# A change to a kernel

A Trainium2 kernel in raw Bass. Each change is traced through the code before it is run; then its result is given, and at the end why.

## The inputs

From the reference program:

~~~python
D_MODEL = 1024
BATCH = 1
SEQ = 256
DEPTH = 2
POOL_WINDOWS = (2, 4, 8, 16)
POOL_GROUP = 128
POOL_WIDTH = POOL_GROUP * len(POOL_WINDOWS)
ATTN_HEADS = 8
HEAD_DIM = 64
ATTN_WIDTH = ATTN_HEADS * HEAD_DIM
MOBA_BLOCK = 256
MOBA_TOPK = 3
Q_CHUNK = 64
RNN_BLOCKS = 10
RNN_BLOCK = 128
RNN_WIDTH = RNN_BLOCKS * RNN_BLOCK
RNN_CONV = 4
RG_C = 8.0
D_FF = 2816
FFN_CONV = 3
EPS = 1e-6
NEG_INF = -1e30
N_EVEN = (DEPTH + 1) // 2
N_ODD = DEPTH // 2
PLE_DIM = 256
Q_BLOCK = 128
MLA_HEADS = 8
MLA_Q_RANK = 256
MLA_KV_RANK = 128
MLA_NOPE = 64
MLA_ROPE = 32
MLA_V = 64
ROPE_THETA = 10000.0
DIFF_HEADS = 4
DIFF_QK = 64
DIFF_V = 128
WIN_HEADS = 8
WIN_KV_HEADS = 2
WIN_GROUP = WIN_HEADS // WIN_KV_HEADS
WIN_HEAD_DIM = 64
WINDOW = 128
N_ALIBI = DIFF_HEADS + WIN_HEADS
N_BRANCH = 3
BRANCH_WIDTH = 512
CONV_WIDTH = 3
IN_COLS = sum(IN_SPLITS)
_drawn_inputs = setup_inputs
def setup_inputs(seed=0):
    out = dict(first_inputs(seed))
    for name, value in second_inputs(seed + 1).items():
        if name != "x":
            out[name + "_2"] = value
    return out
def setup_inputs(seed=0):
    import zlib
    import numpy as np
    out = dict(_drawn_inputs(seed))
    spreads = {}
    factors = {'pa_q_gain': 4.505,
     'pa_k_gain': 4.939,
     'rg_b_a': 8.0,
     'rg_b_x': 8.0,
     'ffn_conv_b': 3.988,
     'g_q_lora_2': 8.0,
     'g_kv_lora_2': 8.0,
     'g_mla_q_2': 8.0,
     'g_mla_k_2': 8.0,
     'g_diff_q_2': 3.311,
     'g_diff_k_2': 3.445,
     'lam_q1_2': 9.197,
     'lam_q2_2': 8.0,
     'lam_k2_2': 5.05,
     'g_diff_out_2': 3.131,
     'g_win_q_2': 8.0,
     'g_win_k_2': 8.0,
     'conv_b_2': 5.702,
     'g_ple_2': 2.692,
     'g_ple_in_2': 7.198}
    for name, (base, spread) in spreads.items():
        noise = np.random.default_rng([zlib.crc32(name.encode()), seed]).standard_normal(out[name].shape)
        drawn = base * np.exp(spread * noise) if base else spread * noise
        out[name] = jnp.asarray(drawn.astype(out[name].dtype))
    for name, factor in factors.items():
        out[name] = (out[name] * factor).astype(out[name].dtype)
    return out
~~~

## The kernel

This version passes the check below. Parts that the changes do not touch are left out, as marked.

~~~python
from contextlib import ExitStack
import concourse.bass as bass
from concourse import mybir
ALU = mybir.AluOpType
ACT = mybir.ActivationFunctionType
AX = mybir.AxisListType
F32 = mybir.dt.float32
F32R = mybir.dt.float32r
I32 = mybir.dt.int32
P = 128
S = 256
D = 1024
DT = D // P
# ... lines 14 to 19 left out
LAM0 = (0.8 - 0.6 * 2.718281828459045 ** (-0.3 * 0), 0.8 - 0.6 * 2.718281828459045 ** (-0.3 * 1))
# ... lines 21 to 25 left out
STAGES = ("pa", "ffn0", "rg", "ffn1", "hy0", "hf0", "ple0", "hy1", "hf1", "ple1")
UNITS = {"pa": 12, "ffn": 33, "rg": 15, "hy": 35, "hf": 33, "ple": 5}
GAIN = {"pa": "norm_mix0", "ffn0": "norm_ffn0", "rg": "norm_mix1", "ffn1": "norm_ffn1", "hy0": "g_mix0", "hf0": "g_ffn0",
# ... lines 29 to 34 left out
def kind(stage):
    return stage.rstrip("01") if stage != "pa" else "pa"
# ... lines 37 to 55 left out
def build(nc, W, XT, CON, CON0, VEC, PW, RW, PE_T, POSR, POSC, LAM, OUT, stages=STAGES):
# ... lines 57 to 59 left out
    with ExitStack() as ctx:
# ... lines 61 to 64 left out
        bank = [ctx.enter_context(nc.psum_tensor(f"bank{i}", [P, 512], F32)) for i in range(8)]
# ... lines 66 to 72 left out
        crs = sb("crs", [P, 3, S])
# ... lines 74 to 77 left out
        h_hi = sb("h_hi", [P, DT, S], F32R)
# ... lines 79 to 81 left out
        pe_hi = sb("pe_hi", [P, 2 * S], F32R)
        pe_lo = sb("pe_lo", [P, 2 * S], F32R)
        con = sb("con", [P, con_w])
        vec = sb("vec", [P, vec_w])
        wide = sb("wide", [P, 24, S])
# ... lines 87 to 91 left out
        geo = sb("geo", [P, 4, S])
# ... lines 93 to 96 left out
        sums = sb("sums", [P, 24, 2])
# ... lines 98 to 102 left out
        posf, half_sin = lg[:, 1, 0:S], lg[:, 1, S:2 * S]
# ... lines 104 to 106 left out
        lamt = small[:, 11:21]
# ... lines 108 to 117 left out
        def v_(name, j=0, w=1):
            a, _ = vec_at[name]
            return vec[:, a + j:a + j + w]
        def pair(t, j):
            return t[:, 2 * j:2 * j + 2, :].rearrange("p a n -> p (a n)")
        names = """con_in x_in vec_in pos_in pa_in pool_in rg_in pe_in out_done
            setup geo_trig geo_ready lam_exp rgc_act rgc_ready
            hi_done lo_done w_used
            x_up sq_ready sq_sum st_done rms_done rinv_done hhi_done h_ready scaled
            acc_done br_up mg_up ple_ev h2hi h2_ready
            grp_done in_ev hst_mm krsq hroot hr_ready bc_done qk_done
            cst_done crms cf_done chi c_ready rope_mm rope_done kro_done
            s_done lp_done exp_done pt_done pt_ev pv_done o_ev od_free od_ss od_root
# ... lines 131 to 137 stand in the diff
        def plus(c, i, k):
            return c if i is None else i * k + c
        class Chain:
            def __init__(self, eng, s):
                self.eng, self.s, self.n, self.i, self.k = eng, sems[s], 0, None, 0
            def __call__(self, ins):
                self.n += 1
                ins.then_inc(self.s, 1)
                self.eng.wait_ge(self.s, plus(self.n, self.i, self.k))
# ... lines 147 to 152 left out
        used = [s for s in STAGES if s in stages]
        first = base[used[0]]
        B = {s: base[s] - first for s in used}
        N_UNITS = min(base[used[-1]] + UNITS[kind(used[-1])] - first + 3, n_units - first)
        NORM = {s: i for i, s in enumerate(used)}
# ... lines 158 to 162 left out
        ples = [s for s in used if kind(s) == "ple"]
# ... lines 164 to 171 left out
        def scaled_before(s):
            return sum(SCALED[kind(a)] for a in used[:used.index(s)])
# ... lines 174 to 179 left out
        LAST = {"pa": [11], "ffn": [32], "rg": [14], "hf": [32], "hy": [26, 28, 30, 34], "ple": [0, 4]}
        gemms = [(s, j) for s in used for j in range(len(LAST[kind(s)]))]
        def acc_ready(eng, s, j, b):
            if b < 3:
                eng.wait_ge(sems["acc_done"], 3 * gemms.index((s, j)) + b + 1)
            else:
                eng.wait_ge(sems["w_used"], B[s] + LAST[kind(s)][j] + 1)
        def acc_free(eng, s, j, b):
# ... lines 188 to 194 stand in the diff
                else:
                    eng.wait_ge(sems["x_up"], 4 * NORM[ps] + b + 1)
        PLAN = {
            "pa": dict(groups=8, parts=0, pairs=[4], maps=8, ogroups=2, opairs=2),
            "hy": dict(groups=30, parts=5, pairs=[4, 3, 6], maps=24, ogroups=8, opairs=6)}
# ... lines 200 to 207 left out
        def nsets(s):
            return sum(len(PLAN[kind(a)]["pairs"]) for a in atts[:atts.index(s)])
        def group_ready(eng, s, e):
            ub = B[s]
            if kind(s) == "pa" or e <= 10:
                eng.wait_ge(sems["w_used"], ub + e + 1)
            elif e in (11, 12, 14, 15, 16):
                eng.wait_ge(sems["grp_done"], total(s, "parts") + {11: 1, 12: 2, 14: 3, 15: 4, 16: 5}[e])
            else:
                eng.wait_ge(sems["w_used"], ub + {13: 11, 17: 12}.get(e, e - 5) + 1)
# ... lines 218 to 272 left out
        def _(sp):
            sp.dma_start(vec[:], VEC).then_inc(sems["vec_in"], 16)
            sp.dma_start(x[:], XT).then_inc(sems["x_in"], 16)
            sp.dma_start(raw[:, 0], W[first]).then_inc(raw_in[0], 16)
            sp.dma_start(con[:], CON).then_inc(sems["con_in"], 16)
            sp.dma_start(raw[:, 1], W[first + 1]).then_inc(raw_in[1], 16)
            sp.dma_start(posr, POSR.broadcast_to([P, S]))\
              .then_inc(sems["pos_in"], 16)
            sp.dma_start(posc, POSC).then_inc(sems["pos_in"], 16)
            sp.dma_start(lamv, LAM.broadcast_to([P, 8 * 64])).then_inc(sems["pos_in"], 16)
            if "pa" in used:
                sp.dma_start(pa_con, CON0).then_inc(sems["pa_in"], 16)
                sp.dma_start(wide[:, 13:15].rearrange("p a n -> p (a n)"), PW).then_inc(sems["pool_in"], 16)
# ... lines 286 to 294 stand in the diff
            link = Chain(act, "act_chain")
            def split(n0, i=None):
                act.wait_ge(raw_in[n0 % NRAW], plus(16 * (n0 // NRAW + 1), i, 48))
                if n0 >= NW:
                    act.wait_ge(sems["w_used"], plus(n0 - NW + 1, i, 6))
                nc.scalar.activation(w_hi[:, n0 % NW], raw[:, n0 % NRAW], ACT.Copy).then_inc(sems["hi_done"], 1)
            def after(n, i=None):
                if i is None:
                    while state["split"] <= min(n + 3, N_UNITS - 1):
                        split(state["split"])
# ... lines 305 to 327 stand in the diff
                    .then_inc(sems["rms_done"], 1)
            def ffn(s):
                f, ub, causal = ffs.index(s), B[s], kind(s) == "ffn"
                cols = f"cf{s[-1]}" if causal else f"cg{s[-1]}"
                nt, tap = (4, 2) if causal else (2, 1)
                T = qk[:, 0:4, :]
                c0 = scaled_before(s)
                def taps(t, s0, i):
                    o = vec_at[cols][0] + 4 * (nt * s0 + t)
# ... lines 337 to 339 left out
                def step(s0, i=None):
# ... lines 341 to 372 left out
                    if s0 and s0 != FF_STEPS - 2:
                        act.wait_ge(sems["w_used"], plus(u + 3, i, 6))
                    nc.scalar.activation(pair(y_hi[:, y_slot(s0)], 0), pair(qk, 3), ACT.Copy).then_inc(sems["yhi"], 1)
                    if s0 and late and s0 != FF_STEPS - 2:
                        after(u + 2, i)
                for s0 in range(3):
                    step(s0)
                with act.Fori(0, LOOPED // 2) as i:
                    step(3, i)
                    step(4, i)
# ... lines 383 to 388 stand in the diff
                    group_ready(act, s, e)
                else:
                    act.wait_ge(sems["scaled"], c)
                b = bank[(total(s, "groups") + e) % 2]
                z = b[:, src]
                if len(dst.shape) == 3:
                    z = z.rearrange("p (a n) -> p a n", a=2)
                last = nc.scalar.activation(dst, z, ACT.Copy)
                if square is not None:
                    last = nc.scalar.activation(square, b[:, src], ACT.Square)
                last.then_inc(sems["in_ev"], 1)
            def token_values(s, e, o, src=0, w=256):
                group_ready(act, s, e)
                act.wait_ge(sems["rinv_done"], NORM[s] + 1)
# ... lines 403 to 419 left out
            def turn(s, u):
# ... lines 421 to 423 left out
                if u[0] == "map":
                    nc.scalar.activation(pt[:, u[1] % 2], src, ACT.Copy).then_inc(sems["pt_ev"], 1)
# ... lines 426 to 428 left out
                else:
                    nc.scalar.activation(ot_tiles(s, u[1]), src, ACT.Copy).then_inc(sems["pt_ev"], 1)
# ... lines 431 to 446 left out
            def branch_input(s, p):
                ub = B[s]
                act.wait_ge(sems["pt_ev"], use_no(s, ("pair", p)) + 1)
                if p >= 2:
                    act.wait_ge(sems["w_used"], ub + 25 + p - 1)
# ... lines 452 to 454 left out
            def attention(s, fillers):
                n = PLAN[kind(s)]["maps"]
                for i in range(n + 1):
# ... lines 458 to 470 left out
                    if kind(s) == "hy" and i == 8:
                        act.wait_ge(sems["od_ss"], hys.index(s) + 1)
# ... lines 473 to 476 left out
            def to_h(s, src, j):
                nc.scalar.activation(pair(h_hi, j), pair(src, j), ACT.Copy).then_inc(sems["h2hi"], 1)
            def pa(s):
# ... lines 480 to 490 left out
                for j in range(2):
                    act.wait_ge(sems["pm_done"], j + 1)
                    for t in range(2):
                        last = nc.scalar.activation(hf[:, 2 * j + t], bank[j][:, t * S:(t + 1) * S], ACT.Copy,
                                                    scale=v_("pool_scale", 2 * j + t))
# ... lines 496 to 503 left out
            def rg_constants():
                link(nc.scalar.activation(rgt[:, 0], lamr, ACT.Abs))
                nc.scalar.activation(rgt[:, 1], rgt[:, 0], ACT.Exp, scale=-1.0).then_inc(sems["rgc_act"], 1)
                act.wait_ge(sems["rgc_act"], 1)
                nc.scalar.activation(rgt[:, 2], rgt[:, 1], ACT.Ln, bias=1.0).then_inc(sems["rgc_act"], 1)
            def rg(s):
# ... lines 510 to 512 left out
                def scaled(u):
                    act.wait_ge(sems["scaled"], c0 + RG_SCALED.index(u) + 1)
# ... lines 515 to 529 left out
                for k in range(RG_STEPS):
# ... lines 531 to 535 left out
                    for t in range(2):
                        last = nc.scalar.activation(qk[:, 6 + t], bank[7][:, t * S:(t + 1) * S], ACT.Tanh, bias=hb(t, 6),
                                                    scale=0.5)
# ... lines 539 to 542 left out
                    for t in range(2):
                        last = nc.scalar.activation(qk[:, 8 + t], qk[:, 4 + t], ACT.Tanh, scale=col(cpos, t),
# ... lines 545 to 548 left out
                    nc.scalar.activation(pair(qk, 7), pair(qk, 6), ACT.Sqrt, scale=0.25).then_inc(sems["rsb"], 1)
# ... lines 550 to 554 left out
                            gelu(k + 1)
                        after(at(f"x{k + 1}"))
                    else:
                        gelu(k)
                        after(at("o3"))
# ... lines 560 to 576 stand in the diff
                        act.wait_ge(sems["cst_done"], 2 * L + 2)
                        for j, (dim, w) in enumerate(((256, 0), (128, 1))):
                            nc.scalar.activation(crs[:, j], bank[6][:, j * S:(j + 1) * S], ACT.Sqrt, bias=eps,
                                                 scale=1.0 / dim).then_inc(sems["crms"], 1)
                    evacuate(s, e, pair(qk, e - 2), set_slot(s, e - 2))
                act.wait_ge(sems["cf_done"], L + 1)
                nc.scalar.activation(y_hi[:, 0].rearrange("p a n -> p (a n)"), ot[:, 0], ACT.Copy)
                nc.scalar.activation(y_hi[:, 1, 0], ot[:, 1, 0:S], ACT.Copy).then_inc(sems["chi"], 1)
# ... lines 585 to 597 left out
                nc.scalar.activation(set_slot(s, 6)[:, 0:S], b[:, 0:S], ACT.Square).then_inc(sems["in_ev"], 1)
# ... lines 599 to 607 left out
                nc.scalar.activation(krs[:, 0:S], cq[:, 3], ACT.Square).then_inc(sems["krsq"], 1)
# ... lines 609 to 614 left out
                for b in range(3):
                    g = wide[:, 8 * b:8 * b + 8].rearrange("p a n -> p (a n)")
# ... lines 617 to 624 left out
                    to_h(s, sq, j)
                for n in range(30, 34):
                    after(ub + n)
            def ple(s):
                L, ub = ples.index(s), B[s]
# ... lines 630 to 646 stand in the diff
                norm(s)
                act.wait_ge(sems["pe_in"], 16 * (ffs_hf.index(s) + 1))
                nc.scalar.activation(pe_hi[:], val[:, 0:512], ACT.Copy).then_inc(sems["pehi"], 1)
                ffn(s)
            act.wait_ge(sems["setup"], 1)
            act.wait_ge(sems["vec_in"], 16)
            if "rg" in used:
                rg_constants()
            for s in used:
                k = kind(s)
                if k == "ffn":
                    if s == "ffn0":
                        act.dma_start(wide[:, 0:10].rearrange("p a n -> p (a n)"), RW).then_inc(sems["rg_in"], 16)
                    norm(s)
                    ffn(s)
                else:
                    {"pa": pa, "rg": rg, "hy": hy, "hf": hf_, "ple": ple}[k](s)
        @block.vector
        def _(dve):
# ... lines 666 to 668 left out
            def split(n0, i=None):
                dve.wait_ge(sems["hi_done"], plus(n0 + 1, i, 6))
                V.tensor_tensor(w_lo[:, n0 % NW], raw[:, n0 % NRAW], w_hi[:, n0 % NW].bitcast(F32), ALU.subtract)\
                    .then_inc(sems["lo_done"], 1)
            def after(n, i=None):
                if i is None:
                    while state["split"] <= min(n + 3, N_UNITS - 1):
                        split(state["split"])
                        state["split"] += 1
                else:
                    split(n + 3, i)
            def low(s, j):
                dve.wait_ge(sems["hhi_done"], 4 * NORM[s] + j + 1)
                for t in (2 * j, 2 * j + 1):
                    last = V.scalar_tensor_tensor(out=h_lo[:, t], in0=x[:, t], scalar=v_(GAIN[s], t),
                                                  in1=h_hi[:, t].bitcast(F32), op0=ALU.mult, op1=ALU.subtract)
                last.then_inc(sems["h_ready"], 1)
# ... lines 686 to 709 stand in the diff
                dve.wait_ge(sems["rinv_done"], k + 1)
            def scale(bk, w=2 * S):
                z = bk[:, 0:w].rearrange("p (a n) -> p a n", a=w // S)
                return V.tensor_tensor(z, z, rinv.unsqueeze(1).broadcast_to([P, w // S, S]), ALU.mult)\
                    .then_inc(sems["scaled"], 1)
            def scale_group(s, e):
                group_ready(dve, s, e)
                scale(bank[(total(s, "groups") + e) % 2], S if kind(s) == "hy" and e == 10 else 2 * S)
            def evacuate(s, e, dst):
                group_ready(dve, s, e)
                z = bank[(total(s, "groups") + e) % 2][:].rearrange("p (a n) -> p a n", a=2)
                V.tensor_tensor(dst, z, rinv.unsqueeze(1).broadcast_to([P, 2, S]), ALU.mult).then_inc(sems["in_ev"], 1)
            def update(s, j):
                for b in range(4):
                    acc_ready(dve, s, j, b)
                    V.tensor_tensor(pair(x, b), pair(x, b), bank[b][:], ALU.add).then_inc(sems["x_up"], 1)
                    onward(s, b)
            def ffn(s):
                f, ub, causal = ffs.index(s), B[s], kind(s) == "ffn"
                cols = f"cf{s[-1]}" if causal else f"cg{s[-1]}"
                nt = 4 if causal else 2
                T = qk[:, 0:4, :]
# ... lines 732 to 740 left out
                def step(s0, i=None):
# ... lines 742 to 744 left out
                    dve.wait_ge(sems["w_used"], plus(u + 1, i, 6))
# ... lines 746 to 757 left out
                    dve.wait_ge(sems["w_used"], plus(u + 2, i, 6))
# ... lines 759 to 914 left out
            def rg(s):
                norm(s)
                at = lambda u: B[s] + RG_ORDER.index(u)
                def gate(k):
                    dve.wait_ge(sems["w_used"], at(f"g{k}") + 1)
                    g = qk[:, 2:4] if k % 2 == 0 else qk[:, 22:24]
                    V.tensor_tensor(g, bank[4][:].rearrange("p (a n) -> p a n", a=2),
                                    rinv.unsqueeze(1).broadcast_to([P, 2, S]), ALU.mult).then_inc(sems["scaled"], 1)
                def branch(k):
                    dve.wait_ge(sems["w_used"], at(f"x{k}") + 1)
# ... lines 925 to 936 left out
                def gates(k):
# ... lines 938 to 942 left out
                    V.scalar_tensor_tensor(out=pair(qk, 6), in0=pair(qk, 6), scalar=1.0, in1=pair(qk, 4),
                                           op0=ALU.add, op1=ALU.mult).then_inc(sems["rm"], 1)
# ... lines 945 to 950 left out
                def out(k):
# ... lines 952 to 956 left out
                    if k >= 2:
                        dve.wait_ge(sems["w_used"], at(f"o{k - 2}") + 1)
# ... lines 959 to 987 left out
            def geometry():
                dve.wait_ge(sems["pos_in"], 48)
                dve.wait_ge(sems["con_in"], 16)
                link(V.tensor_copy(posf, posr))
                link(V.tensor_copy(poscf, posc))
                for q in range(2):
                    V.tensor_scalar(geo[:, q], posf, poscf[:, q:q + 1], None, ALU.subtract)
                    last = V.tensor_scalar(geo[:, 2 + q], posf, -1.0, poscf[:, q:q + 1], ALU.mult, ALU.add)
                link(last)
                link(V.tensor_tensor(pair(geo, 0), pair(geo, 0), pair(geo, 1), ALU.max))
                V.tensor_tensor(c_("win_mask"), c_("win_mask"), pair(geo, 0), ALU.add)
                A, K = geo[:, 2], geo[:, 3]
                link(V.tensor_scalar(A, posf, c_("freq"), None, ALU.mult))
                link(V.tensor_scalar(K, A, 1.0 / TWO_PI, ROUND, ALU.mult, ALU.add))
                link(V.tensor_scalar(K, K, ROUND, None, ALU.subtract))
                for part in TWO_PI_PARTS:
                    link(V.scalar_tensor_tensor(out=A, in0=K, scalar=-part, in1=A, op0=ALU.mult, op1=ALU.add))
                V.tensor_scalar(A, A, PI_LOW, -PI_LOW, ALU.min, ALU.max).then_inc(sems["geo_trig"], 1)
            def cosines():
                dve.wait_ge(sems["geo_trig"], 2)
                link(V.tensor_tensor(half_sin, half_sin, half_sin, ALU.mult))
                V.tensor_scalar(geo[:, 2], half_sin, -2.0, 1.0, ALU.mult, ALU.add).then_inc(sems["geo_ready"], 1)
                dve.wait_ge(sems["geo_ready"], 1)
            def rotate(dst, n, src_bank, rope):
                dve.wait_ge(sems["rope_mm"], rope + 1)
                tmp = lg[:, 0, 0:n * S].rearrange("p (a n) -> p a n", a=n)
                src = src_bank[:, 0:n * S].rearrange("p (a n) -> p a n", a=n)
                C = geo[:, 2].unsqueeze(1).broadcast_to([P, n, S])
                Z = geo[:, 3].unsqueeze(1).broadcast_to([P, n, S])
                V.tensor_tensor(tmp, src, Z, ALU.mult)
                link(V.tensor_tensor(dst, dst, C, ALU.mult))
# ... lines 1019 to 1026 stand in the diff
                    z = lamv.rearrange("p (a b n) -> p a b n", a=4, b=2)
# ... lines 1028 to 1046 stand in the diff
                    for t in tiles:
                        last = V.scalar_tensor_tensor(out=cq[:, t], in0=cq[:, t],
                                                      scalar=v_(f"g_cq{c}", t) if j == 0 else v_(f"g_ckv{c}"),
                                                      in1=crs[:, j], op0=ALU.mult, op1=ALU.mult)
                last.then_inc(sems["cf_done"], 1)
                V.tensor_scalar(crs[:, 2], cq[:, 3], v_(f"g_krope{c}"), None, ALU.mult).then_inc(sems["kro_done"], 1)
# ... lines 1053 to 1057 left out
                for k in range(4):
                    head_norm(s, k, (2 * k, 2 * k + 1), (v_(f"g_diff{c}", 2 * k), v_(f"g_diff{c}", 2 * k + 1)))
# ... lines 1060 to 1070 left out
                rotate(crs[:, 2:3], 1, bank[7], 2 * L).then_inc(sems["kro_done"], 1)
# ... lines 1072 to 1086 left out
                for b in range(3):
                    dve.wait_ge(sems["sig_done"], 3 * L + b + 1)
                    after(ub + 25 + 2 * b)
                    for j in range(4):
                        acc_ready(dve, s, b, j)
                        g = pair(wide, 4 * b + j)
                        V.tensor_tensor(g if b else pair(sq, j), g, bank[j][:], ALU.mult).then_inc(sems["br_up"], 1)
                        if b:
                            dve.wait_ge(sems["br_up"], 12 * L + 4 * b + j + 1)
                            last = V.tensor_tensor(pair(sq, j), pair(sq, j), g, ALU.add)
                            if b == 2:
                                last.then_inc(sems["mg_up"], 1)
                            elif j == 3:
                                link(last)
                    after(ub + 26 + 2 * b)
                for u in range(31, 34):
                    after(ub + u)
# ... lines 1104 to 1129 stand in the diff
                rg_constants()
            dve.wait_ge(sems["x_in"], 16)
            for s in used:
                k = kind(s)
                if k in ("ffn", "hf"):
                    norm(s)
                    ffn(s)
                else:
                    {"pa": pa, "rg": rg, "hy": hy, "ple": ple}[k](s)
        @block.gpsimd
        def _(pool):
            link = Chain(pool, "pool_chain")
            G = nc.gpsimd
            def low(dst, src, hi):
                return G.tensor_tensor(dst, src, hi.bitcast(F32), ALU.subtract)
            def ffn(s):
                f = ffs.index(s)
                with pool.Fori(0, FF_STEPS - 2) as i:
                    pool.wait_ge(sems["yhi"], i + (FF_STEPS * f + 1))
                    low(pair(y_lo[:, 0], 0), pair(qk, 3), pair(y_hi[:, 0], 0)).then_inc(sems["ffy"], 1)
                for s0 in (FF_STEPS - 2, FF_STEPS - 1):
                    a = y_slot(s0)
                    pool.wait_ge(sems["yhi"], FF_STEPS * f + s0 + 1)
                    low(pair(y_lo[:, a], 0), pair(qk, 3), pair(y_hi[:, a], 0)).then_inc(sems["ffy"], 1)
            def to_h(s, src):
                a = atts.index(s)
                for j in range(4):
                    pool.wait_ge(sems["h2hi"], 4 * a + j + 1)
                    low(pair(h_lo, j), pair(src, j), pair(h_hi, j)).then_inc(sems["h2_ready"], 1)
            def pooling(s):
# ... lines 1160 to 1166 left out
                for g in range(4):
                    r = (pool_a if g % 2 == 0 else pool_b)[:, g, 8:8 + S]
                    link(G.tensor_tensor(r, r, pa_con[:, (2 + g) * S:(3 + g) * S], ALU.mult))
                    last = G.tensor_tensor(pool_u[:, g, 8:8 + S], r, pool_u[:, g, 8:8 + S], ALU.subtract)
                last.then_inc(sems["pool_p"], 1)
            if "pa" in used:
                for t in (pool_u, pool_a, pool_b):
                    last = G.memset(t[:, :, 0:8], 0.0)
                link(last)
            for s in used:
# ... lines 1177 to 1180 left out
                elif k in ("ffn", "hf"):
                    if k == "hf":
                        pool.wait_ge(sems["pehi"], ffs_hf.index(s) + 1)
                        low(pe_lo[:], val[:, 0:512], pe_hi[:]).then_inc(sems["pe_ready"], 1)
                    ffn(s)
                elif k == "rg":
# ... lines 1187 to 1192 stand in the diff
                    low(y_lo[:, 0].rearrange("p a n -> p (a n)"), ot[:, 0], y_hi[:, 0].rearrange("p a n -> p (a n)"))
                    low(y_lo[:, 1, 0], ot[:, 1, 0:S], y_hi[:, 1, 0]).then_inc(sems["c_ready"], 1)
                    for p in range(6):
                        pool.wait_ge(sems["bhi"], 6 * L + p + 1)
                        low(y_lo[:, p % 2].rearrange("p a n -> p (a n)"), ot_tiles(s, p), y_hi[:, p % 2].rearrange("p a n -> p (a n)"))\
# ... lines 1198 to 1200 left out
        def _(pe):
            T = nc.tensor
            ones = c_("ones")
            def three(out, w, a, start, stop, **kw):
                T.matmul(out, w[0], a[0], start=start, stop=False, **kw)
                T.matmul(out, w[0], a[1], start=False, stop=False, **kw)
                return T.matmul(out, w[1], a[0], start=False, stop=stop, **kw)
            def cols(n, a, w):
                return w_hi[:, n % NW, a:a + w], w_lo[:, n % NW, a:a + w]
            def unit(n, i=None):
                pe.wait_ge(sems["lo_done"], plus(n + 1, i, 6))
# ... lines 1212 to 1220 left out
            def first_unit(s, out):
                n = B[s]
                unit(n)
                for k in range(8):
                    pe.wait_ge(sems["h_ready"], 4 * NORM[s] + k // 2 + 1)
                    for t in range(2):
                        m = three(out[:, t * S:(t + 1) * S], cols(n, k * 256 + t * 128, 128), (h_hi[:, k], h_lo[:, k]),
                                  k == 0 and t == 0, k == 7, skip_group_check=True)
                m.then_inc(sems["w_used"], 1)
                normed(s)
            def normed(s):
                k = NORM[s]
                if k == 0:
                    pe.wait_ge(sems["con_in"], 16)
                pe.wait_ge(sems["sq_sum"], k + 1)
                for t in range(2):
                    m = T.matmul(bank[6][:, 0:S], ones, sq[:, t], start=t == 0, stop=t == 1)
                if s in atts:
                    for kt in range(2):
                        for t in range(2):
# ... lines 1241 to 1257 stand in the diff
                return [(h_hi[:, 2 * j + k], h_lo[:, 2 * j + k]) for k in range(2)]
            def ffn(s):
                f, ub, causal = ffs.index(s), B[s], kind(s) == "ffn"
                def step(s0, i=None):
                    u = ub + (3 * s0 - 1 if s0 else 0) - (s0 == FF_STEPS - 1)
                    done = lambda c: plus(FF_STEPS * f + s0 + c, i, 2)
                    ba, bb = ff_banks(s0)
                    if s0:
                        unit(u, i)
                        if s0 >= 2:
                            if causal:
                                pe.wait_ge(sems["cvu"], plus(FF_STEPS * causals.index(s) + s0 - 1, i, 2))
# ... lines 1270 to 1272 left out
                        column_tile(u, 1, ba[:, S:2 * S]).then_inc(sems["w_used"], 1)
# ... lines 1274 to 1278 left out
                    elif s0 == 1:
                        pe.wait_ge(sems["rms_done"], NORM[s] + 1)
                    column_tile(u + 1, 0, bb[:, 0:S])
                    column_tile(u + 1, 1, bb[:, S:2 * S]).then_inc(sems["w_used"], 1)
# ... lines 1283 to 1300 left out
            def feature_unit(s, n, e):
# ... lines 1302 to 1304 left out
                column_tile(n, 1, b[:, S:2 * S]).then_inc(sems["w_used"], 1)
            def token_unit(s, n, e):
# ... lines 1307 to 1309 left out
                token_tile(n, 1, 0, 256, b[:, S:2 * S]).then_inc(sems["w_used"], 1)
            def set_stat(s, j, k, tiles, group, first_, last_, before=None):
# ... lines 1312 to 1315 left out
                for a, (sel, t) in enumerate(tiles):
                    end = last_ and a == len(tiles) - 1
# ... lines 1318 to 1365 left out
            def outputs(s, i):
                m = att_maps(s)[i]
                g = total(s, "ogroups") + m["g"]
                if m["slot"] == 0 and m["g"] >= 2:
                    if kind(s) == "hy" and m["g"] - 2 < 4:
                        pe.wait_ge(sems["od_free"], 4 * hys.index(s) + m["g"] - 1)
# ... lines 1372 to 1394 left out
            def half_units(s, n0, e0, count):
                def fill(i):
# ... lines 1397 to 1403 left out
                    if i % 2:
                        m.then_inc(sems["w_used"], 1)
                return fill
            def pa(s):
# ... lines 1408 to 1429 left out
                for j in range(4):
                    pe.wait_ge(sems["h2_ready"], 4 * atts.index(s) + j + 1)
                    onto(s, 0, ub + 8 + j, h_parts(j), j == 0, j == 3)
            def rg(s):
# ... lines 1434 to 1436 left out
                def columns(u, b):
                    unit(at(u))
                    column_tile(at(u), 0, bank[b][:, 0:S])
                    column_tile(at(u), 1, bank[b][:, S:2 * S]).then_inc(sems["w_used"], 1)
                def gate(k):
# ... lines 1442 to 1444 left out
                    pe.wait_ge(sems["scaled"], c0 + RG_SCALED.index(f"g{k - 1}") + 1)
# ... lines 1446 to 1483 left out
            def hy(s):
# ... lines 1485 to 1488 left out
                for e in range(2, 6):
                    feature_unit(s, ub + e, e)
                    if e == 2:
# ... lines 1492 to 1495 left out
                        T.matmul(bank[6][:, S:2 * S], ones, sq[:, 2], start=True, stop=True).then_inc(sems["cst_done"], 1)
# ... lines 1497 to 1500 left out
                T.matmul(bank[7][:, 0:S], c_("perm"), crs[:, 2], start=True, stop=True).then_inc(sems["rope_mm"], 1)
# ... lines 1502 to 1512 left out
                token_tile(ub + 10, 1, 128, 128, b[:, S + 128:2 * S]).then_inc(sems["w_used"], 1)
                pe.wait_ge(sems["c_ready"], L + 1)
                unit(ub + 11)
                for e in range(11, 14):
# ... lines 1517 to 1521 left out
                    m.then_inc(sems["grp_done" if e < 13 else "w_used"], 1)
# ... lines 1523 to 1537 left out
                for kt in range(2):
# ... lines 1539 to 1541 left out
                    m.then_inc(sems["grp_done" if kt == 0 else "w_used"], 1)
# ... lines 1543 to 1552 left out
                for t in range(2):
                    m = T.matmul(bank[7][:, t * S:(t + 1) * S], c_("perm"), qk[:, 17 + t], start=True, stop=True)
# ... lines 1555 to 1558 left out
                for b in range(3):
                    for j in range(2):
# ... lines 1561 to 1564 left out
                            pe.wait_ge(sems["o_ev"], total(s, "opairs") + 6)
                        onto(s, b, ub + 25 + p, y_parts(p % 2), j == 0, j == 1)
                for j in range(4):
                    pe.wait_ge(sems["h2_ready"], 4 * atts.index(s) + j + 1)
                    onto(s, 3, ub + 31 + j, h_parts(j), j == 0, j == 3)
# ... lines 1570 to 1584 stand in the diff
                    ffn(s)
                else:
                    {"pa": pa, "rg": rg, "hy": hy, "ple": ple}[k](s)
def const_table():
    import numpy as np
# ... lines 1590 to 1597 left out
    put("ones", np.ones((P, P)))
# ... lines 1599 to 1662 left out
    for L in range(2):
# ... lines 1664 to 1705 left out
    for L in range(2):
# ... lines 1707 to 1716 left out
    for L in range(2):
# ... lines 1718 to 1749 left out
    args.append(nc.dram_tensor("OUT", (P, DT, S), mb.dt.float32, kind="ExternalOutput").ap())
# ... lines 1751 to 1753 left out
~~~

## The check

Each version is built for the chip and then run in the instruction-level simulator with its race detector on. The run must end, and the outputs must be finite and agree with the reference within bounds. A version can fail by a data race, a semaphore race, a deadlock, NaN or inf, wrong values, a read of memory that it has not written, or a refusal by the build. The simulator fills memory that was never written with NaN and refuses most reads of bytes that still belong to an earlier tile.

## Change 1, to the kernel above

~~~diff
--- before.py
+++ after.py
@@ -131,7 +131,7 @@
             pool_p pm_done psc sig_done bhi b_ready
             tu tg cvu cvg gelu ymul yhi ffy
             rgelu rtx xcv rmm rsig rth rm rsb rgy ryhi ry_ready
-            est_done erms pehi pe_ready
+            est_sum est_done erms ecr e_ready pehi pe_ready
             act_chain dve_chain pool_chain""".split()
         sems = {n: sem(n) for n in names}
         raw_in = [sem(f"raw_in{i}") for i in range(NRAW)]
@@ -188,7 +188,10 @@
             i = gemms.index((s, j))
             if i:
                 ps, pj = gemms[i - 1]
-                if kind(ps) == "hy" and pj < 3:
+                if kind(s) == "ple":
+                    if j:
+                        eng.wait_ge(sems["x_up"], 4 * NORM[s] - 3 + b)
+                elif kind(ps) == "hy" and pj < 3:
                     eng.wait_ge(sems["br_up"], 12 * hys.index(ps) + 4 * pj + b + 1)
                 elif kind(ps) == "ple":
                     eng.wait_ge(sems["ple_ev"], 8 * ples.index(ps) + 4 * pj + b + 1)
@@ -286,9 +289,10 @@
             for n in range(2, N_UNITS):
                 sp.wait_ge(sems["lo_done"], n - 1)
                 sp.dma_start(raw[:, n % NRAW], W[stored(n)]).then_inc(raw_in[n % NRAW], 16)
-            sp.wait_ge(sems["x_up"], 4 * len(used))
-            sp.dma_start(OUT, x[:]).then_inc(sems["out_done"], 16)
-            sp.wait_ge(sems["out_done"], 16)
+            for j in range(4):
+                sp.wait_ge(sems["x_up"], 4 * len(used) - 3 + j)
+                sp.dma_start(OUT[:, 2 * j:2 * j + 2], x[:, 2 * j:2 * j + 2]).then_inc(sems["out_done"], 16)
+            sp.wait_ge(sems["out_done"], 64)
         @block.scalar
         def _(act):
             state = {"split": 0}
@@ -305,23 +309,30 @@
                         state["split"] += 1
                 else:
                     split(n + 3, i)
+            def high(s, j):
+                k = NORM[s]
+                if k == 0:
+                    act.wait_ge(sems["x_in"], 16)
+                else:
+                    act.wait_ge(sems["x_up"], 4 * k + j - 3)
+                for t in (2 * j, 2 * j + 1):
+                    last = nc.scalar.activation(h_hi[:, t], x[:, t], ACT.Copy, scale=v_(GAIN[s], t))
+                last.then_inc(sems["hhi_done"], 1)
             def norm(s, between=None):
                 k = NORM[s]
-                for j in range(4):
-                    if k == 0:
-                        act.wait_ge(sems["x_in"], 16)
-                    else:
-                        act.wait_ge(sems["x_up"], 4 * k + j - 3)
-                    for t in (2 * j, 2 * j + 1):
-                        last = nc.scalar.activation(h_hi[:, t], x[:, t], ACT.Copy, scale=v_(GAIN[s], t))
-                    last.then_inc(sems["hhi_done"], 1)
+                if k and kind(used[k - 1]) == "ple":
+                    after(B[s] - 2)
+                else:
+                    for j in range(4):
+                        high(s, j)
                 if k == 0:
                     after(-3)
+                if between:
+                    after(B[s] - 1)
+                    between()
                 for j in range(4):
                     nc.scalar.activation(pair(sq, j), pair(x, j), ACT.Square).then_inc(sems["sq_ready"], 1)
-                if between:
-                    between()
-                after(B[s] - 1)
+                after(B[s] + (1 if between else -1))
                 act.wait_ge(sems["st_done"], k + 1)
                 w = S + 2 if s in atts else S
                 nc.scalar.activation(rinv_t[:, 0:w], bank[6][:, 0:w], ACT.Sqrt, bias=eps, scale=1.0 / D)\
@@ -383,6 +394,7 @@
                 state["split"] = ub + 3 * (3 + LOOPED) + 2
                 for s0 in range(3 + LOOPED, FF_STEPS):
                     step(s0)
+                after(ub + 31)
             def evacuate(s, e, dst, square=None, src=slice(0, 512)):
                 c = scale_no(s, e)
                 if c is None:
@@ -560,17 +572,16 @@
             def hy(s):
                 L, ub, c = hys.index(s), B[s], s[-1]
                 norm(s)
-                if L == 0:
-                    act.wait_ge(sems["geo_trig"], 1)
-                    nc.scalar.activation(geo[:, 3], geo[:, 2], ACT.Sin)
-                    nc.scalar.activation(half_sin, geo[:, 2], ACT.Sin, scale=0.5).then_inc(sems["geo_trig"], 1)
-                if L == 0:
-                    act.wait_ge(sems["lam_exp"], 1)
-                    nc.scalar.activation(lamt[:, 4:8], lamt[:, 0:4], ACT.Exp).then_inc(sems["lam_exp"], 1)
                 after(ub)
                 evacuate(s, 0, ot[:, 0], pair(sq, 0))
                 after(ub + 1)
                 evacuate(s, 1, ot[:, 1], pair(sq, 1))
+                if L == 0:
+                    act.wait_ge(sems["lam_exp"], 1)
+                    nc.scalar.activation(lamt[:, 4:8], lamt[:, 0:4], ACT.Exp).then_inc(sems["lam_exp"], 1)
+                    act.wait_ge(sems["geo_trig"], 1)
+                    nc.scalar.activation(geo[:, 3], geo[:, 2], ACT.Sin)
+                    nc.scalar.activation(half_sin, geo[:, 2], ACT.Sin, scale=0.5).then_inc(sems["geo_trig"], 1)
                 for e in (2, 3, 4, 5):
                     after(ub + e)
                     if e == 2:
@@ -630,17 +641,20 @@
                 def embedding():
                     for b in range(4):
                         acc_ready(act, s, 0, b)
-                        nc.scalar.activation(pair(wide, b), bank[b][:], ACT.Copy)
-                        nc.scalar.activation(pair(wide, 4 + b), bank[b][:], ACT.Square).then_inc(sems["ple_ev"], 1)
+                        for t in range(2):
+                            nc.scalar.activation(wide[:, 2 * b + t], bank[4 + b][:, t * S:(t + 1) * S], ACT.Copy,
+                                                 scale=v_(f"g_ple{s[-1]}", 2 * b + t))
+                        nc.scalar.activation(pair(wide, 4 + b), bank[4 + b][:], ACT.Square).then_inc(sems["ple_ev"], 1)
                 norm(s, embedding)
-                after(ub)
                 act.wait_ge(sems["est_done"], L + 1)
                 nc.scalar.activation(crs[:, 1], bank[7][:, 0:S], ACT.Sqrt, bias=eps, scale=1.0 / D).then_inc(sems["erms"], 1)
-                for n in range(1, 4):
-                    after(ub + n)
+                after(ub + 2)
+                i = used.index(s) + 1
                 for b in range(4):
                     act.wait_ge(sems["scaled"], scaled_before(s) + b + 1)
                     nc.scalar.activation(pair(wide, 8 + b), bank[b][:], ACT.Sigmoid).then_inc(sems["ple_ev"], 1)
+                    if i < len(used):
+                        high(used[i], b)
             def hf_(s):
                 L = int(s[-1])
                 act.dma_start(val[:, 0:512], PE_T[L]).then_inc(sems["pe_in"], 16)
@@ -686,24 +700,24 @@
             def onward(s, b):
                 i = used.index(s) + 1
                 behind = {0: [], 1: [0], 2: [1], 3: [2, 3]}
-                if kind(s) == "ple":
-                    behind = {0: [], 1: [], 2: [0, 1], 3: [2, 3]}
                 if i < len(used):
                     for j in behind[b]:
                         low(used[i], j)
-            def norm(s):
+            def norm(s, ahead=-2, behind=-1):
                 k = NORM[s]
                 if k == 0:
                     for j in range(4):
                         low(s, j)
                     after(-3)
+                else:
+                    after(B[s] + ahead)
                 dve.wait_ge(sems["sq_ready"], 4 * k + 2)
                 link(V.tensor_tensor(pair(sq, 0), pair(sq, 0), pair(sq, 1), ALU.add))
                 dve.wait_ge(sems["sq_ready"], 4 * k + 3)
                 link(V.tensor_tensor(pair(sq, 0), pair(sq, 0), pair(sq, 2), ALU.add))
                 dve.wait_ge(sems["sq_ready"], 4 * k + 4)
                 V.tensor_tensor(pair(sq, 0), pair(sq, 0), pair(sq, 3), ALU.add).then_inc(sems["sq_sum"], 1)
-                after(B[s] - 1)
+                after(B[s] + behind)
                 dve.wait_ge(sems["rms_done"], k + 1)
                 w = S + 2 if s in atts else S
                 V.reciprocal(rinv_t[:, 0:w], rinv_t[:, 0:w]).then_inc(sems["rinv_done"], 1)
@@ -1019,8 +1033,6 @@
                 return V.tensor_tensor(dst, dst, tmp, ALU.add)
             def hy(s):
                 L, ub, c = hys.index(s), B[s], s[-1]
-                if L == 0:
-                    geometry()
                 norm(s)
                 scale_group(s, 0)
                 if L == 0:
@@ -1028,19 +1040,21 @@
                     link(V.tensor_tensor(lamp, z[:, :, 0], z[:, :, 1], ALU.mult))
                     V.tensor_reduce(lamt[:, 0:4], lamp, AX.X, ALU.add).then_inc(sems["lam_exp"], 1)
                 V.tensor_scalar(nsink, v_(f"sink{c}", 0, 8), -1.0, None, ALU.mult)
-                if L == 0:
-                    cosines()
-                    dve.wait_ge(sems["lam_exp"], 2)
-                    for a in range(2):
-                        link(V.tensor_tensor(lamt[:, 8 + a:9 + a], lamt[:, 4 + 2 * a:5 + 2 * a], lamt[:, 5 + 2 * a:6 + 2 * a],
-                                             ALU.subtract))
-                        link(V.tensor_scalar(lamt[:, 8 + a:9 + a], lamt[:, 8 + a:9 + a], LAM0[a], None, ALU.add))
                 after(ub)
                 scale_group(s, 1)
+                if L == 0:
+                    geometry()
                 after(ub + 1)
                 for e in range(2, 6):
                     scale_group(s, e)
                     after(ub + e)
+                    if L == 0 and e == 2:
+                        cosines()
+                        dve.wait_ge(sems["lam_exp"], 2)
+                        for a in range(2):
+                            link(V.tensor_tensor(lamt[:, 8 + a:9 + a], lamt[:, 4 + 2 * a:5 + 2 * a], lamt[:, 5 + 2 * a:6 + 2 * a],
+                                                 ALU.subtract))
+                            link(V.tensor_scalar(lamt[:, 8 + a:9 + a], lamt[:, 8 + a:9 + a], LAM0[a], None, ALU.add))
                 for j, tiles in ((0, (0, 1)), (1, (2,))):
                     dve.wait_ge(sems["crms"], 2 * L + j + 1)
                     link(V.reciprocal(crs[:, j], crs[:, j]))
@@ -1104,26 +1118,23 @@
                 update(s, 3)
             def ple(s):
                 L, ub = ples.index(s), B[s]
-                norm(s)
-                after(ub)
+                norm(s, -1, 1)
                 dve.wait_ge(sems["erms"], L + 1)
-                link(V.reciprocal(crs[:, 1], crs[:, 1]))
-                for t in range(8):
-                    last = V.scalar_tensor_tensor(out=wide[:, t], in0=wide[:, t], scalar=v_(f"g_ple{s[-1]}", t), in1=crs[:, 1],
-                                                  op0=ALU.mult, op1=ALU.mult)
-                link(last)
-                for u in range(1, 4):
-                    after(ub + u)
-                acc_ready(dve, s, 1, 0)
-                scale(bank[0])
+                V.reciprocal(crs[:, 1], crs[:, 1]).then_inc(sems["ecr"], 1)
+                i = used.index(s) + 1
                 for b in range(4):
-                    if b < 3:
-                        acc_ready(dve, s, 1, b + 1)
-                        scale(bank[b + 1])
+                    acc_ready(dve, s, 1, b)
+                    scale(bank[b])
+                    if b == 0:
+                        after(ub + 2)
+                    elif i < len(used):
+                        low(used[i], b - 1)
                     dve.wait_ge(sems["ple_ev"], 8 * L + 5 + b)
+                    dve.wait_ge(sems["e_ready"], 4 * L + b + 1)
                     link(V.tensor_tensor(pair(wide, 8 + b), pair(wide, 8 + b), pair(wide, b), ALU.mult))
                     V.tensor_tensor(pair(x, b), pair(x, b), pair(wide, 8 + b), ALU.add).then_inc(sems["x_up"], 1)
-                    onward(s, b)
+                if i < len(used):
+                    low(used[i], 3)
             V.memset(eps, EPS).then_inc(sems["setup"], 1)
             dve.wait_ge(sems["vec_in"], 16)
             if "rg" in used:
@@ -1187,6 +1198,18 @@
                     for q in range(RG_STEPS):
                         pool.wait_ge(sems["ryhi"], q + 1)
                         low(pair(y_lo[:, q % 2], 0), pair(qk, 10), pair(y_hi[:, q % 2], 0)).then_inc(sems["ry_ready"], 1)
+                elif k == "ple":
+                    L = ples.index(s)
+                    pool.wait_ge(sems["ple_ev"], 8 * L + 4)
+                    for b in range(1, 4):
+                        last = G.tensor_tensor(pair(wide, 4), pair(wide, 4), pair(wide, 4 + b), ALU.add)
+                        if b < 3:
+                            link(last)
+                    last.then_inc(sems["est_sum"], 1)
+                    pool.wait_ge(sems["ecr"], L + 1)
+                    for b in range(4):
+                        e = wide[:, 2 * b:2 * b + 2]
+                        G.tensor_tensor(e, e, crs[:, 1:2].broadcast_to([P, 2, S]), ALU.mult).then_inc(sems["e_ready"], 1)
                 elif k == "hy":
                     L = hys.index(s)
                     pool.wait_ge(sems["chi"], L + 1)
@@ -1241,17 +1264,32 @@
                             m = T.matmul(bank[6][:, S + kt:S + kt + 1], sq[:, t, kt * P:(kt + 1) * P], ones[:, 0:1],
                                          start=t == 0, stop=t == 1)
                 m.then_inc(sems["st_done"], 1)
-            def onto(s, j, n, act_parts, begin, end, i=None, free=True):
+            def onto(s, j, n, act_parts, begin, end, i=None, free=True, banks=bank[0:4], between=None):
                 unit(n, i)
                 for m in range(8):
+                    if between and m == 4:
+                        between()
                     if begin and m % 2 == 0 and free:
                         acc_free(pe, s, j, m // 2)
                     for k in range(2):
-                        last = three(bank[m // 2][:, (m % 2) * S:(m % 2 + 1) * S], cols(n, k * 1024 + m * 128, 128),
+                        last = three(banks[m // 2][:, (m % 2) * S:(m % 2 + 1) * S], cols(n, k * 1024 + m * 128, 128),
                                      act_parts[k], begin and m % 2 == 0 and k == 0, end and k == 1, skip_group_check=True)
                     if end and m in (1, 3, 5):
                         last.then_inc(sems["acc_done"], 1)
                 last.then_inc(sems["w_used"], 1)
+            def onto_last_two(s, j, n, parts):
+                unit(n)
+                unit(n + 1)
+                for b in range(4):
+                    for u in range(2):
+                        for m in (2 * b, 2 * b + 1):
+                            for k in range(2):
+                                last = three(bank[b][:, (m % 2) * S:(m % 2 + 1) * S], cols(n + u, k * 1024 + m * 128, 128),
+                                             parts[u][k], False, u == 1 and k == 1, skip_group_check=True)
+                        if b == 3:
+                            last.then_inc(sems["w_used"], 1)
+                    if b < 3:
+                        last.then_inc(sems["acc_done"], 1)
             def y_parts(slot):
                 return [(y_hi[:, slot, k], y_lo[:, slot, k]) for k in range(2)]
             def h_parts(j):
@@ -1570,15 +1608,20 @@
             def ple(s):
                 L, ub = ples.index(s), B[s]
                 pe.wait_ge(sems["pe_ready"], L + 1)
-                onto(s, 0, ub, [(pe_hi[:, k * S:(k + 1) * S], pe_lo[:, k * S:(k + 1) * S]) for k in range(2)], True, True)
-                normed(s)
-                pe.wait_ge(sems["ple_ev"], 8 * L + 4)
-                for t in range(8):
-                    m = T.matmul(bank[7][:, 0:S], ones, wide[:, 8 + t], start=t == 0, stop=t == 7)
-                m.then_inc(sems["est_done"], 1)
+                onto(s, 0, ub, [(pe_hi[:, k * S:(k + 1) * S], pe_lo[:, k * S:(k + 1) * S]) for k in range(2)], True, True,
+                     banks=bank[4:8])
+                def sums():
+                    pe.wait_ge(sems["ple_ev"], 8 * L + 4)
+                    normed(s)
+                    pe.wait_ge(sems["est_sum"], L + 1)
+                    for t in range(2):
+                        m = T.matmul(bank[7][:, 0:S], ones, wide[:, 8 + t], start=t == 0, stop=t == 1)
+                    m.then_inc(sems["est_done"], 1)
                 for j in range(4):
                     pe.wait_ge(sems["h_ready"], 4 * NORM[s] + j + 1)
-                    onto(s, 1, ub + 1 + j, h_parts(j), j == 0, j == 3)
+                    if j < 2:
+                        onto(s, 1, ub + 1 + j, h_parts(j), j == 0, False, between=sums if j else None)
+                onto_last_two(s, 1, ub + 3, [h_parts(2), h_parts(3)])
             for s in used:
                 k = kind(s)
                 if k in ("ffn", "hf"):
~~~

### Trace

1. The diff, hunk by hunk.
 - Names: semaphores `est_sum`, `ecr`, `e_ready` are added.
 - `acc_free`: new `kind(s) == "ple"` branch on `x_up` for banks 0-3.
 - SP: OUT and `x` are stored in four slices, `out_done` to 64.
 - ACT `norm`: `high(s, j)` is split out (`h_hi`, `hhi_done`), the order of `after` and the squares alters, and the loop is skipped after a ple.
 - ACT `ffn`: `after(ub + 31)`.
 - ACT `hy`: the Sin and Exp work moves below `evacuate(s, 1, ...)`.
 - ACT `ple`: the embedding is read from `bank[4 + b]` with the `g_ple` scale, and `high(used[i], b)` joins the sigmoid loop.
 - DVE `onward` and `norm`: the ple case is dropped and `after` offsets are added.
 - DVE `hy`: geometry and cosines move later.
 - DVE `ple`: a new loop with `low(used[i], b - 1)`, `ecr` and `e_ready`.
 - Pool: ple work on `wide` tiles 8-15 and 0-7, reading `crs[:, 1]`.
 - PE: `onto` gains `banks` and `between`, `onto_last_two` is new, and ple is rewritten.

2. Accumulator release. For ple, j=1, bank b waits `x_up >= 4*NORM[s] - 3 + b`. The preceding hf stage's update of bank b is increment 4*(NORM-1)+b+1, the same number. For j=0 no wait is made, since the target is `bank[4:8]`. The last feed-forward steps read those banks before their y tiles existed, and PE consumed those y tiles before reaching ple, though part of that code is left out. The next stage's release of banks 0-3 uses `ple_ev` at 8L+4+b+1, which is the sigmoid of bank b.

3. Counts. The embedding `onto` gives three `acc_done` and one `w_used`. Units ub+1 and ub+2 give one `w_used` each. `onto_last_two` gives three `acc_done` for banks 0-2 and two `w_used` in bank 3. `acc_ready(..., 1, 3)` waits for ub+5, matching five units. The last reads of each weight unit precede its own increment, so weight slots are not freed early.

4. Does `sums` clobber an unread bank? It waits for `ple_ev` 8L+4, after all four embedding banks are copied and squared. Only then are bank 6 (`normed`) and bank 7 (`est_done`) written. Closed.

5. Can ple lock up? ACT does `high` 0-3, `after(B-1)`, the embedding, the squares, then `after(B+1)`. The `after` counters point to three weight slots (six-unit period, `n + 3`), so the last wait needs unit ub+1 finished. PE finishes ub+1 without `sums`, which sits in the middle of ub+2. DVE splits up to ub+2 before its norm sums, then up to ub+4. Units ub+3 and ub+4 therefore have their weights. `est_sum` comes from Pool after `ple_ev` 8L+4, and DVE gets `erms` before giving `ecr`. No cycle is present.

6. DVE/ACT hand-off in the gate loop. At b=0 DVE scales bank 0, ACT makes the sigmoid, DVE gives `x_up`, and ACT runs `high(next, 0)`. At b=1 DVE scales bank 1, then `low(next, 0)` waits for `hhi_done`, which that `high` gives. Then sigmoid 1 follows. The later trips are alike, and `low(next, 3)` comes after the loop. No deadlock.

7. Pool. `crs[:, 1:2]` broadcast gives [P, 2, S], matching `e`; all operands are SBUF, so the bar on GpSimd touching PSUM is not met. The adds reduce four pairs into tiles 8-9, which PE reads after `est_sum`. `e_ready` 4L+b+1 precedes DVE's read of `pair(wide, b)`. The scale by `g_ple` commutes with the later multiply by `crs`. Closed.

8. `hy0`. DVE gives `lam_exp` after group 0, then scales group 1, then does geometry. ACT evacuates 0 and 1, waits `lam_exp` 1, then `geo_trig` 1. `cosines` waits for 2 after group 2 has been scaled and `after(ub + 2)`; ACT reaches its own `after(ub + 2)` once its Sin is issued. No cycle. Where `posr` and `posc` lie is left out, so whether their bytes are reused earlier cannot be tested.

9. Now the early writes to `h_hi`. `high(used[i], b)` writes tiles 2b and 2b+1 of `h_hi`, while the gate GEMM of the present ple still reads `h_hi` through `h_parts`. Is every tile past its last PE read?
 - PE order: unit ub+1 reads tiles 0-1, and ub+2 reads tiles 2-3. Then `onto_last_two(s, 1, ub + 3, [h_parts(2), h_parts(3)])` loops bank by bank: for each b it reads tiles 4-5 (u=0) and tiles 6-7 (u=1).
 - b=0: ACT's `high(next, 0)` writes tiles 0-1 after bank 0's `acc_done`, which follows ub+1. Safe.
 - b=1: tiles 2-3, last read in ub+2. Safe.
 - b=2: tiles 4-5. Bank 3, u=0 in PE still reads exactly `h_hi[:, 4]` and `h_hi[:, 5]`, with 12 matmuls, after bank 2's `acc_done`.
 - b=3: tiles 6-7 wait on work that follows `w_used` ub+5. Safe.

10. What could order the b=2 case? For ple0, i is the index of hy1, so the call is live. With N = NORM[ple0], `high` waits `x_up >= 4*(N+1) + 2 - 3 = 4N+3`, the third increment in ple0. DVE gives it after `acc_ready(dve, s, 1, 2)`, which waits only for `acc_done` of bank 2, then `scale`, `low(next, 1)`, `ple_ev` 8L+7 and `e_ready` 4L+3. The sigmoid waits for the third `scaled`, which comes from that same scale.
 - `e_ready` depends on `ecr` and `est_done`, all from before bank 3.
 - ACT's `after(ub + 2)` asks for `w_used` ub+3, the end of unit ub+2; the increments for ub+3 and ub+4 are in bank 3.
 - DVE's wait on ub+5 is at b=3, after the third `x_up`.
 So nothing orders the ACT write of tiles 4-5 after the PE bank 3 reads.

11. Is it hidden by engine order? PE and ACT are separate instruction streams joined only by semaphores, as the Trainium skill's architecture page states. `acc_done` from bank 2 covers completed matmuls up to bank 2 only. Bank 3's 24 matmuls run beside the DVE and ACT chain, so the write may also land late by luck, but the ordering is missing.

12. Is `h_lo` hit as well? `low(next, 2)` writes `h_lo` tiles 4-5 at b=3, after `acc_ready(dve, s, 1, 3)` waited for `w_used` ub+5. It is ordered. The fault is in `h_hi` alone. In the old code `high` for hy1 ran only after all four sigmoids, hence after bank 3.

13. hy1's first group uses bank 0 (38 groups before it). PE's first matmul needs `h_ready`, which follows `high(next, 0)`, after sigmoid 0 read bank 0. Closed. The OUT slices wait for the matching `x_up` of each pair. Closed.

14. Weighing: counts, deadlocks, PSUM banks and values close. The one standing fault is the ACT write of `h_hi` tiles 4-5 for hy1 against PE's bank 3 reads of the same tiles in ple0. The missing order holds on every schedule, so the race detector is expected to report it.

Verdict before the run: it fails with a data race (chance of passing: 8 in 100).

### Result

The version failed with a data race.

~~~text
RaceCondition: Single-core race (core 0)
WRITE(h_hi) without proper synchronization with prior op READ(h_hi) which is PE instruction #8422, but this WRITE is only synchronized with PE instructions through #8413.
Prior Instruction I-13053 :  PE Matmult out=[dt.float32@bank3_set+256:[[512, 128], [1, 256]]] in=[dt.float32r@h_hi_set+1024:[[2048, 128], [1, 256]], dt.float32r@w_lo_set+4992:[[6144, 128], [1, 128]]] start_tensor_calc=False stop_tensor_calc=False tile_size=(128, 128) tile_position=(0, 0) 
Current Instruction I-2149 : ACT Activation wait:S[x_up]>=27 out=[dt.float32r@h_hi_set+1024:[[2048, 128], [1, 256]]] in=[dt.float32@x_set+1024:[[2048, 128], [1, 256]], 0, dt.float32@vec_set+636:[[788, 128], [1, 1]], 0] func=ActivationFunctionType.Copy 
~~~

## Trying a fix

Steps 9 and 10 found it: x_up>=27 is 4N+3 with N=6, and h_hi offset 1024 is tile 4, read by PE #8422 into bank 3. ACT holds PE only through #8413. The ACT write needs PE's bank 3 completion first, which w_used ub+5 gives.

~~~diff
--- before.py
+++ after.py
@@ -655,4 +655,6 @@
                     nc.scalar.activation(pair(wide, 8 + b), bank[b][:], ACT.Sigmoid).then_inc(sems["ple_ev"], 1)
                     if i < len(used):
+                        if b == 2:
+                            acc_ready(act, s, 1, 3)
                         high(used[i], b)
             def hf_(s):
~~~

`acc_ready(act, s, 1, 3)` waits for `w_used` ub+5, raised by the last bank 3 matmul, so tiles 4 to 7 are past every read of ple0 before `high` writes them. PE needs nothing from ACT after the second sigmoid to finish bank 3, and DVE already waits for this count at b=3, so no cycle arises. Tiles 0 to 3 stay early. The remaining risk is a second fault in hy1, hf1 or ple1, which the run may not have reached. Chance of passing: 83 in 100.

The patched version passed the check.

The run confirms that the added wait removes the reported race and that no other check fails; the patched version was not run on a chip. The patch cures the fault. It asks a little more than needed: unit ub+4's part of bank 3 reads tiles 6 and 7, yet `high(used[i], 2)` now waits for it too, giving up that write's overlap with that part of bank 3. So the write does not need all of bank 3, as the try says. `onto_last_two` already raises `w_used` on the last `u == 0` matmul of bank 3, so a wait for `w_used` at ub+4 would be enough for tiles 4 and 5; that wait was not run.

## Why change 1 failed

The deciding rule is in the Trainium skill's architecture page: engines run in parallel and only semaphores order them. Before the change these lines were protected by `high` running in the next stage's `norm`, behind the fourth sigmoid, whose `scaled` followed the end of the gate GEMM. A chip has the same missing order and could read hy1's values into ple0. Whether timing would expose it is not run.

The trace in hindsight. The trace's forecast was right, and by the true cause. Steps 9 and 10 decided it.

Step 9 has one false count: "still reads exactly `h_hi[:, 4]` and `h_hi[:, 5]`, with 12 matmuls". Bank 3 with u = 0 has 12 matmuls, but `three` reads `a[0]` in two of each three, so 8 read `h_hi` and 4 read `h_lo`.

The first result settles the missing order for tile 4. The patched version supports the closings on deadlock, on `h_lo` and on the moved geometry in the simulator. Step 2 partly rested on left-out feed-forward lines, and step 8 left the place of `posr` and `posc` open.

To carry over. When the next stage's write of a GEMM's activations is moved forward, check that the wait which releases each tile's write covers the last read of that tile. Where units are reordered bank by bank, that read can be in a later bank than the one whose completion releases the write.
